# A change to a kernel

A Trainium2 kernel in Tile for eight cores. Each change is traced through the code before it is run; then its result is given, and at the end why.

## The inputs

From the reference program:

~~~python
D_MODEL = 2048
BATCH = 1
SEQ = 512
DEPTH = 1
D_SSM = D_MODEL // 2
D_ATT = D_MODEL - D_SSM
SSM_HEADDIM = 64
SSM_HEADS = D_SSM // SSM_HEADDIM
SSM_GROUPS = 2
SSM_HPG = SSM_HEADS // SSM_GROUPS
SSM_STATE = 128
CONV_WIDTH = 4
CHUNK = 128
D_CONV = D_SSM + 2 * SSM_GROUPS * SSM_STATE
ATT_HEADDIM = 64
ATT_HEADS = D_ATT // ATT_HEADDIM
ATT_KV_HEADS = 2
ATT_QPK = ATT_HEADS // ATT_KV_HEADS
WINDOW = 128
D_KV = ATT_KV_HEADS * ATT_HEADDIM
PEER_HEADS = 8
PEER_KEYS = 128
PEER_EXPERTS = PEER_KEYS * PEER_KEYS
PEER_TOPK = 16
PEER_QDIM = 256
PEER_HALF = PEER_QDIM // 2
PEER_TOKEN_BLOCK = 128
N_MOD = 6
ALPHA = (2.0 * DEPTH) ** 0.25
BETA = (8.0 * DEPTH) ** -0.25
EPS = 1e-5
SPLIT_IDX = (D_SSM,
             D_SSM + D_CONV,
             D_SSM + D_CONV + SSM_HEADS,
             D_SSM + D_CONV + SSM_HEADS + D_ATT,
             D_SSM + D_CONV + SSM_HEADS + D_ATT + D_KV)
D_IN = SPLIT_IDX[-1] + D_KV
kernel_name = "hybrid_ssd_swa_peer_deepnorm_adaln"
~~~

The reference program's inputs, by name, type and shape, before any split over the cores:

~~~text
x: bfloat16 [1, 512, 2048]
c: bfloat16 [1, 2048]
w_ada: bfloat16 [1, 2048, 12288]
b_ada: bfloat16 [1, 12288]
w_in: bfloat16 [1, 2048, 3856]
conv_w: bfloat16 [1, 4, 1536]
conv_b: bfloat16 [1, 1536]
dt_bias: bfloat16 [1, 16]
a_log: bfloat16 [1, 16]
d_skip: bfloat16 [1, 16]
ssm_norm_g: bfloat16 [1, 1024]
attn_sinks: bfloat16 [1, 16]
attn_norm_g: bfloat16 [1, 1024]
w_out: bfloat16 [1, 2048, 2048]
ln1_g: bfloat16 [1, 2048]
ln1_b: bfloat16 [1, 2048]
peer_w_q: bfloat16 [1, 2048, 2048]
peer_sub_keys: bfloat16 [1, 8, 2, 128, 128]
peer_u: bfloat16 [1, 16384, 2048]
peer_v: bfloat16 [1, 16384, 2048]
ln2_g: bfloat16 [1, 2048]
ln2_b: bfloat16 [1, 2048]
~~~

## The kernel

This version passes the check below. Parts that the changes do not touch are left out, as marked.

~~~python
from concourse import mybir
import concourse.bass as bass
from concourse.masks import make_identity
BF = mybir.dt.bfloat16
F32 = mybir.dt.float32
U32 = mybir.dt.uint32
A = mybir.AluOpType
AF = mybir.ActivationFunctionType
AX = mybir.AxisListType
PSUM = bass.MemoryType.PSUM
GROUPS = [list(range(8))]
ALPHA = 2.0 ** 0.25
EPS = 1e-5
NEG = -1.0e30
ds = bass.ds
def input_shard_spec():
    every = ("core_a", "core_b", "hbm")
    return {
        "peer_u": (None, every, None),
        "peer_v": (None, every, None),
        "peer_w_q": (None, None, every),
        "peer_sub_keys": (None, every, None, None, None),
    }
def kernel(tc, ins, outs):
# ... lines 25 to 27 left out
    V, S, T, PO = nc.vector, nc.scalar, nc.tensor, nc.gpsimd
    out = outs[0][0]
    def exchange(dst, src, **kw):
        with tc.collective(replica_groups=GROUPS, shared_outs=[dst], sems=1) as cc:
            (sem,) = cc.sems
            inc = cc.remote_dma_broadcast_einops(dst, src, remote_sem=sem, **kw)
            cc.wait_inc(sem, inc, acquire=[dst])
    from contextlib import ExitStack
    root = ExitStack()
    with root:
        const = root.enter_context(tc.tile_pool(name="const", bufs=1))
        big = root.enter_context(tc.tile_pool(name="big", bufs=1))
        wst = root.enter_context(tc.tile_pool(name="wst", bufs=3))
        pmm = root.enter_context(tc.tile_pool(name="pmm", bufs=3, space=PSUM))
        ptp = root.enter_context(tc.tile_pool(name="ptp", bufs=1, space=PSUM))
        put = root.enter_context(tc.tile_pool(name="put", bufs=2, space=PSUM))
        psm = root.enter_context(tc.tile_pool(name="psm", bufs=2, space=PSUM))
        def mm():
            return pmm.tile([128, 512], F32, name="mm", tag="mm")
        def tp():
            return ptp.tile([128, 1024], BF, name="tp", tag="tp")
        def ut():
            return put.tile([128, 1024], BF, name="ut", tag="ut")
        def sm():
            return psm.tile([128, 512], F32, name="sm", tag="sm")
        bulk = []
        def load2(dst, src):
            for k in (0, 8):
                load(dst[:, k:k + 8], src[:, k:k + 8])
        def load(dst, src, depth=2):
            d = nc.sync.dma_start(out=dst, in_=src)
            if len(bulk) >= depth:
                tc.add_manual_dep(d.ins, bulk[-depth].ins.name, mybir.DependencyInfo(mybir.DependencyClass.Sync, mybir.DependencyReason.DATA), reason="few loads in flight")
            bulk.append(d)
        c_sb = const.tile([128, 16], BF, name="c_sb")
        nc.sync.dma_start(out=c_sb[:], in_=ins["c"][0].rearrange("(p k) -> p k", k=16))
        wada = ins["w_ada"][0].rearrange("(p k) n -> p k n", k=16)
        def load_wada(j):
            t = wst.tile([128, 16, 256], BF, name="wa", tag="wa")
            load2(t[:], wada[:, :, ds(pid * 256 + j * 2048, 256)])
            return t
        brow = const.tile([32, 128], BF, name="brow")
        S.dma_start(out=brow[:], in_=ins["b_ada"][0, 0:4096].rearrange("(a b) -> a b", b=128))
        vrow = const.tile([76, 128], BF, name="vrow")
        S.dma_start(out=vrow[0:48, :], in_=ins["conv_w"][0].rearrange("w (b f) -> (w b) f", f=128))
        S.dma_start(out=vrow[48:60, :], in_=ins["conv_b"][0].rearrange("(b f) -> b f", f=128))
        S.dma_start(out=vrow[60:68, :], in_=ins["ssm_norm_g"][0].rearrange("(b f) -> b f", f=128))
        S.dma_start(out=vrow[68:76, :], in_=ins["attn_norm_g"][0].rearrange("(b f) -> b f", f=128))
        wa = [load_wada(0)]
        rows8 = const.tile([8, 8, 256], BF, name="rows8")
# ... lines 78 to 82 left out
        xp = [big.tile([128, 2, 2048], BF, name=f"xp{h}", tag=f"xp{h}") for h in range(2)]
# ... lines 84 to 86 left out
        wi = [big.tile([128, 16, 128], BF, name=f"wi{j}", tag=f"wi{j}") for j in range(4)]
        OZ, OX, OSH, OD, OQ = 0, 1024, 2048, 2560, 2576
# ... lines 89 to 92 left out
        wdt = const.tile([128, 16, 2], BF, name="wdt")
        nc.sync.dma_start(out=wdt[:], in_=win[:, :, ds(pid * 2 + OD, 2)])
        head2 = const.tile([128, 3, 2], BF, name="head2")
        for j, n in enumerate(("dt_bias", "a_log", "attn_sinks")):
            nc.sync.dma_start(out=head2[:, j, :], in_=ins[n][:, ds(pid * 2, 2)].to_broadcast([128, 2]))
        dsk = const.tile([128, 1], BF, name="dsk")
# ... lines 99 to 101 left out
        uT = [big.tile([128, 16, 128], BF, name=f"uT{e}", tag=f"u{e}") for e in range(16)]
        u_in = ins["peer_u"][0]
        def load_u(*es):
            for e in es:
                load(uT[e][:].rearrange("p k e -> p (k e)"), u_in[e * 128:(e + 1) * 128, :])
        ident = const.tile([128, 128], BF, name="ident")
        make_identity(nc, ident[:])
        tri = const.tile([128, 128], F32, name="tri")
        PO.memset(tri[:], 1.0)
        PO.affine_select(out=tri[:], in_=tri[:], pattern=[[1, 128]], compare_op=A.is_ge, fill=0.0, base=0, channel_multiplier=-1)
        cmask = const.tile([128, 128], BF, name="cmask")
        PO.memset(cmask[:], 0.0)
        PO.affine_select(out=cmask[:], in_=cmask[:], pattern=[[1, 128]], compare_op=A.is_ge, fill=NEG, base=0, channel_multiplier=-1)
        band = const.tile([128, 256], BF, name="band")
        PO.memset(band[:], 0.0)
        PO.affine_select(out=band[:, 0:128], in_=band[:, 0:128], pattern=[[1, 128]], compare_op=A.is_gt, fill=NEG, base=0, channel_multiplier=-1)
        PO.affine_select(out=band[:, 128:256], in_=band[:, 128:256], pattern=[[-1, 128]], compare_op=A.is_ge, fill=NEG, base=0, channel_multiplier=1)
        exp8 = const.tile([8, 128], BF, name="exp8")
        PO.memset(exp8[:], 1.0)
        PO.affine_select(out=exp8[:], in_=exp8[:], pattern=[[1, 128]], compare_op=A.is_ge, fill=0.0, base=0, channel_multiplier=-16)
        PO.affine_select(out=exp8[:], in_=exp8[:], pattern=[[-1, 128]], compare_op=A.is_ge, fill=0.0, base=15, channel_multiplier=16)
        q16 = const.tile([128, 16], F32, name="q16")
        V.tensor_reduce(out=q16[:], in_=ident[:].rearrange("p (r q) -> p q r", q=16), axis=AX.X, op=A.add)
        zfold = const.tile([128, 240], BF, name="zfold")
        V.memset(zfold[:], 0.0)
        V.tensor_copy(out=zfold[:, 112:128], in_=q16[:])
        bsum = const.tile([128, 8, 16], F32, name="bsum")
        V.tensor_scalar(out=bsum[:], in0=q16[:].unsqueeze(1).to_broadcast([128, 8, 16]), scalar1=1.0 / 2048, scalar2=None, op0=A.mult)
        ones = const.tile([128, 1], BF, name="ones")
        V.memset(ones[:], 1.0)
        epsc = const.tile([128, 1], F32, name="epsc")
        V.memset(epsc[:], EPS)
        onesf = const.tile([128, 128], F32, name="onesf")
        V.memset(onesf[:], 1.0)
        onesq = const.tile([128, 128], BF, name="onesq")
        V.memset(onesq[:], 1.0)
        negs = const.tile([128, 128], BF, name="negs")
        V.memset(negs[:], NEG)
        nbsum = const.tile([128, 128], F32, name="nbsum")
        V.tensor_scalar(out=nbsum[:], in0=bsum[:].rearrange("p a b -> p (a b)"), scalar1=-1.0, scalar2=None, op0=A.mult)
        mhalf = const.tile([128, 8], F32, name="mhalf")
        V.memset(mhalf[:], -0.5)
        x_own = const.tile([128, 4, 256], BF, name="x_own")
        lnv = const.tile([128, 4, 256], F32, name="lnv")
        modr = const.tile([128, 4, 256], F32, name="modr")
        keysT = const.tile([128, 2, 128], BF, name="keysT")
        u1s = const.tile([128, 4, 256], F32, name="u1s")
        rn = const.tile([128, 4, 4], F32, name="rn")
        front = ExitStack()
        mid = root.enter_context(tc.tile_pool(name="mid", bufs=1))
        midt = root.enter_context(tc.tile_pool(name="midt", bufs=2))
        fp = front.enter_context(tc.tile_pool(name="front", bufs=1))
        ft = front.enter_context(tc.tile_pool(name="ftmp", bufs=2))
        kraw = fp.tile([128, 2, 128], BF, name="kraw")
# ... lines 156 to 160 left out
        wo = wst.tile([128, 2, 2048], BF, name="wo", tag="wa")
        for j in (4, 5):
            t = big.tile([128, 16, 256], BF, name="wax", tag=f"xp{j - 4}")
# ... lines 164 to 172 left out
        selk = fp.tile([128, 2, 64], BF, name="selk")
        for h in range(2):
            V.tensor_copy(out=selk[:, h, :], in_=ident[:, ds(grp * 64, 64)])
        def proj(j):
            p = mm()
            for k in range(16):
                T.matmul(p[:], lhsT=wi[j][:, k, :], rhs=hT[:, k, :], start=(k == 0), stop=(k == 15))
            return p
        pre = [fp.tile([128, 515], BF, name=f"pre{j}", tag=f"pre{j}") for j in range(3)]
        for j in range(3):
            PO.memset(pre[j][:, 0:3], 0.0)
        diagw = fp.tile([128, 12, 128], BF, name="diagw")
        def make_diag(j):
            for w in range(4 * j, 4 * j + 4):
                V.tensor_scalar(out=diagw[:, w, :], in0=ident[:], scalar1=cols[:, w:w + 1], scalar2=None, op0=A.mult)
        conv = {}
        def do_conv(j, nm):
            p2 = mm()
            for w in range(4):
                T.matmul(p2[:], lhsT=diagw[:, 4 * j + w, :], rhs=pre[j][:, w:w + 512], start=(w == 0), stop=(w == 3))
            t = fp.tile([128, 512], BF, name=f"cv{nm}")
            S.activation(out=t[:], in_=p2[:], func=AF.Silu, bias=cols[:, 12 + j:13 + j])
            conv[nm] = t
        def run(*gens):
            gens = list(gens)
            while gens:
                for g in list(gens):
                    if next(g, "end") == "end":
                        gens.remove(g)
        def take(g, n):
            for _ in range(n):
                next(g, None)
                yield
        fill_on = ["v", "s"]
        def u_filler():
            for e in range(16):
                for b in range(2):
                    pt = ut()
                    for k in range(8):
                        T.transpose(pt[:, k * 128:k * 128 + 128], uT[e][:, b * 8 + k, :], ident[:])
                    o = uT[e][:, b * 8:b * 8 + 8, :].rearrange("p k e -> p (k e)")
                    if fill_on[(2 * e + b) % len(fill_on)] == "v":
                        V.tensor_copy(out=o, in_=pt[:])
                    else:
                        S.copy(out=o, in_=pt[:])
                    yield
        def warm(n):
            p = mm()
            for _ in range(n):
                T.matmul(p[:], lhsT=ident[:], rhs=wo[:, 0, 0:512], start=True, stop=True)
        def expand_rows():
            for j in range(4):
                p = ptp.tile([128, 512], F32, name="tpf", tag="tp") if j == 0 else mm()
                T.matmul(p[:, 0:256], lhsT=exp8[:], rhs=rows8[:, j, :], start=True, stop=True)
                T.matmul(p[:, 256:512], lhsT=exp8[:], rhs=rows8[:, 4 + j, :], start=True, stop=True)
                V.tensor_copy(out=lnv[:, j, :], in_=p[:, 0:256])
                V.tensor_copy(out=modr[:, j, :], in_=p[:, 256:512])
        def mods():
            m2c = fp.tile([128, 8], F32, name="m2c")
            mhl = fp.tile([128, 2, 8], BF, name="mhl")
            for part in range(2):
                pc2 = put.tile([128, 512], F32, name="utf", tag="ut")
                for c in range(4):
                    j, h = 2 + 2 * part + c // 2, c % 2
                    for k in range(16):
                        T.matmul(pc2[:, c:c + 1], lhsT=wa[j][:, k, h * 128:h * 128 + 128], rhs=sc[:, k:k + 1], start=(k == 0), stop=(k == 15))
                V.tensor_copy(out=m2c[:, 4 * part:4 * part + 4], in_=pc2[:, 0:4])
                yield
            V.tensor_copy(out=mhl[:, 0], in_=m2c[:])
            V.tensor_tensor(out=mhl[:, 1], in0=m2c[:], in1=mhl[:, 0], op=A.subtract)
            mod2 = big.tile([16, 4, 256], F32, name="mod2", tag="wi2")
            for b in range(2):
                p = sm()
                for c in range(4):
                    for w in range(2):
                        T.matmul(p[0:16, c * 128:c * 128 + 128], lhsT=mhl[:, w, 4 * b + c:4 * b + c + 1].to_broadcast([128, 16]), rhs=ident[:], start=(w == 0), stop=(w == 1))
                S.copy(out=mod2[:, 2 * b:2 * b + 2, :].rearrange("p j f -> p (j f)"), in_=p[0:16, :])
                yield
            pt = tp()
            for c in range(2):
                T.transpose(pt[:, c * 128:c * 128 + 128], kraw[:, c, :], ident[:])
            V.tensor_copy(out=keysT[:].rearrange("p c n -> p (c n)"), in_=pt[:, 0:256])
            modx = big.tile([128, 4, 256], F32, name="modx", tag="recv")
            exchange(modx[:], mod2[:], repeat="R q j f -> S (R q) j f")
            yield
            for j in range(4):
                V.tensor_tensor(out=modr[:, j], in0=modr[:, j], in1=modx[:, j], op=A.add)
            V.scalar_tensor_tensor(out=G2[:], in0=modr[:, 2, :], scalar=1.0, in1=lnv[:, 0, :], op0=A.add, op1=A.mult)
            V.scalar_tensor_tensor(out=B2[:], in0=modr[:, 2, :], scalar=1.0, in1=lnv[:, 1, :], op0=A.add, op1=A.mult)
            V.tensor_tensor(out=B2[:], in0=B2[:], in1=modr[:, 1, :], op=A.add)
            V.tensor_scalar(out=lnv[:, 0:2, :], in0=lnv[:, 0:2, :], scalar1=ALPHA, scalar2=None, op0=A.mult)
        G2 = const.tile([128, 256], F32, name="G2")
        B2 = const.tile([128, 256], F32, name="B2")
        zs = fp.tile([128, 512], F32, name="zs")
        yg = mid.tile([128, 2, 512], BF, name="yg")
        sq = fp.tile([128, 2, 512], BF, name="sq")
        dtb = fp.tile([128, 4, 2], F32, name="dtb")
        zc = fp.tile([128, 1], F32, name="zc")
        edec = big.tile([128, 2, 8, 128], BF, name="edec", tag="wi0")
        st = {}
        ebc, dec = edec[:, 0], edec[:, 1]
        def small(name, n):
            return fp.tile([128, n], F32, name=name)
        def ssm_dt():
# ... lines 277 to 279 left out
            V.tensor_scalar(out=absx[:, 8:10], in0=head2[:, 1, :], scalar1=-1.0, scalar2=None, op0=A.mult)
            S.activation(out=ex[:], in_=absx[:], func=AF.Exp, scale=-1.0, bias=zc[:])
            S.activation(out=lx[:], in_=ex[:, 0:8], func=AF.Ln, bias=1.0)
            dt = fp.tile([128, 4, 2], F32, name="dt")
            av = fp.tile([128, 4, 2], F32, name="av")
            st.update(dt=dt, av8=av[:].rearrange("p c h -> p (c h)"))
            yield
            V.scalar_tensor_tensor(out=dt[:].rearrange("p c h -> p (c h)"), in0=dt8, scalar=0.0, in1=lx[:], op0=A.max, op1=A.add)
            V.scalar_tensor_tensor(out=av[:], in0=dt[:], scalar=-1.0, in1=ex[:, 8:10].unsqueeze(1).to_broadcast([128, 4, 2]), op0=A.mult, op1=A.mult)
            st["pac"] = pac = sm()
            T.matmul(pac[:, 0:8], lhsT=tri[:], rhs=st["av8"], start=True, stop=True)
            T.matmul(pac[:, 8:16], lhsT=onesf[:], rhs=st["av8"], start=True, stop=True)
            yield
            acum, nacum = small("acum", 16), small("nacum", 8)
            dte, dtx = small("dte", 8), small("dtx", 16)
            st.update(nacum=nacum, dtx=dtx)
            V.tensor_copy(out=acum[:], in_=pac[:, 0:16])
            V.tensor_tensor(out=dte[:], in0=acum[:, 8:16], in1=acum[:, 0:8], op=A.subtract)
            S.activation(out=dtx[:, 8:16], in_=acum[:, 8:16], func=AF.Exp)
            S.activation(out=dtx[:, 0:8], in_=dte[:], func=AF.Exp)
            V.tensor_scalar(out=nacum[:], in0=acum[:, 0:8], scalar1=-1.0, scalar2=None, op0=A.mult)
        def ssm_tokens():
            st["pt"] = pt = tp()
            for c in range(4):
                T.transpose(pt[:, c * 128:c * 128 + 128], conv["xs"][:, c * 128:c * 128 + 128], ident[:])
                T.transpose(pt[:, 512 + c * 128:512 + c * 128 + 128], conv["B"][:, c * 128:c * 128 + 128], ident[:])
        def ssm_tokens_out():
            st["Btok"] = fp.tile([128, 4, 128], BF, name="Btok", tag="shr")
            V.tensor_copy(out=st["Btok"][:].rearrange("p c n -> p (c n)"), in_=st["pt"][:, 512:1024])
            st["xdt"] = fp.tile([128, 8, 64], BF, name="xdt")
            V.tensor_tensor(out=st["xdt"][:], in0=st["pt"][:, 0:512].rearrange("p (a f) -> p a f", f=64), in1=st["dt"][:].rearrange("p c h -> p (c h)").unsqueeze(2).to_broadcast([128, 8, 64]), op=A.mult)
        def ssm_decay(half):
            av8 = st["av8"]
            pb, pm = mm(), sm()
            pbv = pb[:].rearrange("p (a l) -> p a l", a=4)
            pmv = pm[:].rearrange("p (a l) -> p a l", a=4)
            for b in range(4):
                ch = half * 4 + b
                T.matmul(pbv[:, b, :], lhsT=av8[:, ch:ch + 1].to_broadcast([128, 128]), rhs=tri[:], start=True, stop=True)
            for b in range(4):
                ch = half * 4 + b
                T.matmul(pmv[:, b, :], lhsT=av8[:, ch:ch + 1].to_broadcast([128, 128]), rhs=tri[:], start=True, stop=False)
                T.matmul(pmv[:, b, :], lhsT=ident[:], rhs=cmask[:], start=False, stop=True)
            yield
            S.activation(out=ebc[:, half * 4:half * 4 + 4, :], in_=pbv[:, :, :], func=AF.Exp)
            for b in range(4):
                ch = half * 4 + b
                S.activation(out=dec[:, ch, :], in_=pmv[:, b, :], func=AF.Exp, bias=st["nacum"][:, ch:ch + 1])
        def ssm_cb():
            st["pcb"] = pcb = put.tile([128, 512], F32, name="utf", tag="ut")
            for c in range(4):
                T.matmul(pcb[:, c * 128:c * 128 + 128], lhsT=conv["B"][:, c * 128:c * 128 + 128], rhs=conv["C"][:, c * 128:c * 128 + 128], start=True, stop=True)
        def ssm_states():
            xde = fp.tile([128, 8, 64], BF, name="xde", tag="pre0")
            V.tensor_tensor(out=xde[:], in0=st["xdt"][:], in1=st["dtx"][:, 0:8].unsqueeze(2).to_broadcast([128, 8, 64]), op=A.mult)
            st["pst"] = pst = ptp.tile([128, 512], F32, name="tpf", tag="tp")
            for c in range(3):
                T.matmul(pst[:, c * 128:c * 128 + 128], lhsT=st["Btok"][:, c, :], rhs=xde[:, 2 * c:2 * c + 2, :].rearrange("p h f -> p (h f)"), start=True, stop=True)
        def by_head(t, h):
            return t.rearrange("p (c h) l -> p h c l", h=2)[:, h]
        def ssm_scale(t, src):
            for h in range(2):
                V.tensor_tensor(out=by_head(t, h), in0=by_head(t, h), in1=src[:].rearrange("p (c l) -> p c l", c=4), op=A.mult)
        def ssm_scan():
            hst = fp.tile([128, 3, 128], F32, name="hst")
            st["prevb"] = prevb = fp.tile([128, 3, 128], BF, name="prevb")
            pst, eend = st["pst"], st["dtx"][:, 8:16]
            V.tensor_copy(out=hst[:, 0, :], in_=pst[:, 0:128])
            for c in range(1, 3):
                for h in range(2):
                    V.scalar_tensor_tensor(out=hst[:, c, h * 64:h * 64 + 64], in0=hst[:, c - 1, h * 64:h * 64 + 64], scalar=eend[:, 2 * c + h:2 * c + h + 1], in1=pst[:, c * 128 + h * 64:c * 128 + h * 64 + 64], op0=A.mult, op1=A.add)
            V.tensor_copy(out=prevb[:], in_=hst[:])
        def ssm_y():
            st["py"] = py = mm()
            for c in range(4):
                for h in range(2):
                    o = py[h * 64:h * 64 + 64, c * 128:c * 128 + 128]
                    T.matmul(o, lhsT=st["xdt"][:, 2 * c + h, :], rhs=dec[:, 2 * c + h, :], start=True, stop=(c == 0))
                    if c:
                        T.matmul(o, lhsT=st["prevb"][:, c - 1, h * 64:h * 64 + 64], rhs=ebc[:, 2 * c + h, :], start=False, stop=True)
        def ssm_out():
            st["y2"] = y2 = fp.tile([128, 512], F32, name="y2")
            V.scalar_tensor_tensor(out=y2[:], in0=conv["xs"][:], scalar=st["dskf"][:], in1=st["py"][:], op0=A.mult, op1=A.add)
            V.tensor_tensor(out=y2[:], in0=y2[:], in1=zs[:], op=A.mult)
            V.tensor_scalar(out=yg[:, 0, :], in0=y2[:], scalar1=cols[:, 15:16], scalar2=None, op0=A.mult)
        pexp = big.tile([128, 8, 256], BF, name="pexp", tag="wi1")
        den, es, rden, sink = small("den", 8), small("es", 8), small("rden", 8), small("sink", 2)
        nm8 = fp.tile([128, 2, 4], F32, name="nm8")
        def att_scores(np_):
            ps = [mm(), mm()]
            pv2 = [p[:].rearrange("p (n s) -> p n s", n=2) for p in ps]
            for nn in range(2):
                n = 2 * np_ + nn
                lo = 128 if n == 0 else 0
                k0 = 0 if n == 0 else (n - 1) * 128
                for h in range(2):
                    T.matmul(pv2[h][:, nn, lo:256], lhsT=qT[h * 64:h * 64 + 64, n * 128:n * 128 + 128], rhs=kT[h * 64:h * 64 + 64, k0:n * 128 + 128], start=True, stop=False)
                for h in range(2):
                    T.matmul(pv2[h][:, nn, lo:256], lhsT=ident[:], rhs=band[:, lo:256], start=False, stop=True)
                    if n == 0:
                        T.matmul(pv2[h][:, nn, 0:128], lhsT=ident[:], rhs=negs[:], start=True, stop=True)
            yield
            for h in range(2):
                mx = ft.tile([128, 2], F32, name="mx", tag="mx")
                V.tensor_reduce(out=mx[:], in_=pv2[h], axis=AX.X, op=A.max)
                V.tensor_scalar(out=nm8[:, h, 2 * np_:2 * np_ + 2], in0=mx[:], scalar1=sink[:, h:h + 1], scalar2=-1.0, op0=A.max, op1=A.mult)
            yield
            for h in range(2):
                for nn in range(2):
                    n = 2 * np_ + nn
                    S.activation(out=pexp[:, 2 * n + h, :], in_=pv2[h][:, nn, :], func=AF.Exp, bias=nm8[:, h, n:n + 1], accum_out=den[:, 2 * n + h:2 * n + h + 1])
        def att_den():
            V.tensor_tensor(out=es[:].rearrange("p (n h) -> p n h", h=2), in0=nm8[:].rearrange("p h n -> p n h"), in1=sink[:].unsqueeze(1).to_broadcast([128, 4, 2]), op=A.add)
            S.activation(out=es[:], in_=es[:], func=AF.Exp)
            yield
            V.tensor_tensor(out=den[:], in0=den[:], in1=es[:], op=A.add)
            V.reciprocal(out=rden[:], in_=den[:])
        def att_diag():
            st["dg"] = dg = diagw[:, 0:8, :]
            for b in (0, 4):
                V.tensor_tensor(out=dg[:, b:b + 4], in0=ident[:].unsqueeze(1).to_broadcast([128, 4, 128]), in1=rden[:, b:b + 4].unsqueeze(2).to_broadcast([128, 4, 128]), op=A.mult)
        def att_values(n, po):
            pt = ptp.tile([128, 512], F32, name="tpf", tag="tp") if n % 2 == 0 else sm()
            ptv = pt[:].rearrange("p (h s t) -> p h s t", h=2, s=2)
            s0 = 1 if n == 0 else 0
            for h in range(2):
                for s in range(s0, 2):
                    T.matmul(ptv[:, h, s, :], lhsT=pexp[:, 2 * n + h, s * 128:s * 128 + 128], rhs=st["dg"][:, 2 * n + h, :], start=True, stop=True)
            yield
            pT = ft.tile([128, 2, 2, 128], BF, name="pT", tag="pT")
            S.copy(out=pT[:, :, s0:2, :], in_=ptv[:, :, s0:2, :])
            yield
            for h in range(2):
                for s in range(s0, 2):
                    T.matmul(po[h * 64:h * 64 + 64, n * 128:n * 128 + 128], lhsT=vtok[:, n - 1 + s, :], rhs=pT[:, h, s, :], start=(s == s0), stop=(s == 1))
        def att_out(po):
            S.activation(out=sq[:, 0, :], in_=st["y2"][:], func=AF.Square)
            S.activation(out=sq[:, 1, :], in_=po[:], func=AF.Square)
            V.tensor_scalar(out=yg[:, 1, :], in0=po[:], scalar1=cols[:, 16:17], scalar2=None, op0=A.mult)
        wq = wst.tile([128, 16, 256], BF, name="wq", tag="wa")
        load2(wq[:], ins["peer_w_q"][0].rearrange("(k p) n -> p k n", p=128))
        manual = {mybir.EngineType.PE, mybir.EngineType.DVE, mybir.EngineType.Activation}
        fill = u_filler()
        with tc.manual_schedule(engines=manual):
            sc = const.tile([128, 16], BF, name="sc")
            S.activation(out=sc[:], in_=c_sb[:], func=AF.Silu)
            pc = sm()
            for j in range(2):
                for h in range(2):
                    for k in range(16):
                        T.matmul(pc[:, 2 * j + h:2 * j + h + 1], lhsT=wa[j][:, k, h * 128:h * 128 + 128], rhs=sc[:, k:k + 1], start=(k == 0), stop=(k == 15))
            m1 = fp.tile([128, 4], F32, name="m1")
            V.tensor_copy(out=m1[:], in_=pc[:, 0:4])
            m1all = fp.tile([128, 8, 4], F32, name="m1all")
            exchange(m1all[:], m1[:], repeat="R p f -> S p R f")
            pt = tp()
            T.transpose(pt[:, 0:32], brow[:], ident[0:32, 0:32])
            bcol = fp.tile([128, 32], F32, name="bcol")
            V.tensor_copy(out=bcol[:], in_=pt[:, 0:32])
            mcol = fp.tile([128, 2, 16], F32, name="mcol")
            V.tensor_tensor(out=mcol[:].rearrange("p j (r h) -> p j r h", h=2), in0=m1all[:].rearrange("p r (j h) -> p j r h", h=2), in1=bcol[:].rearrange("p (j r h) -> p j r h", j=2, h=2), op=A.add)
            V.tensor_scalar(out=mcol[:, 1, :], in0=mcol[:, 1, :], scalar1=1.0, scalar2=None, op0=A.add)
            hT = big.tile([128, 16, 512], BF, name="hT", tag="hT")
            xbanks = [(put, "ut"), (put, "ut"), (pmm, "mm"), (pmm, "mm"), (psm, "sm"), (psm, "sm"), (ptp, "tp"), (pmm, "mm")]
            for tpair in range(2):
                for k4 in range(4):
                    pool, tag = xbanks[4 * tpair + k4]
                    pt = pool.tile([128, 1024], BF, name="xt", tag=tag)
                    for b in range(4):
                        for i in range(2):
                            T.transpose(pt[:, b * 256 + i * 128:b * 256 + i * 128 + 128], xp[tpair][:, i, (4 * k4 + b) * 128:(4 * k4 + b + 1) * 128], ident[:])
                    for b in range(4):
                        kk = 4 * k4 + b
                        o, src = hT[:, kk, tpair * 256:tpair * 256 + 256], pt[:, b * 256:b * 256 + 256]
                        if (4 * tpair + k4) in (0, 2, 4, 5, 7):
                            V.tensor_scalar(out=o, in0=src, scalar1=mcol[:, 1, kk:kk + 1], scalar2=mcol[:, 0, kk:kk + 1], op0=A.mult, op1=A.add)
                        else:
                            S.activation(out=o, in_=src, func=AF.Identity, scale=mcol[:, 1, kk:kk + 1], bias=mcol[:, 0, kk:kk + 1])
            p = mm()
            for t in range(2):
                for k in range(16):
                    T.matmul(p[:, t * 256:t * 256 + 256], lhsT=wi[0][:, k, :], rhs=hT[:, k, t * 256:t * 256 + 256], start=(k == 0), stop=(k == 15))
            shr = fp.tile([128, 512], BF, name="shr", tag="shr")
            V.tensor_copy(out=shr[:], in_=p[:])
            recv = big.tile([128, 8, 512], BF, name="recv", tag="recv")
            exchange(recv[:], shr[:], repeat="R p f -> S p R f")
            pt = tp()
            T.transpose(pt[:, 0:76], vrow[:], ident[0:76, 0:76])
            vcol = fp.tile([128, 76], F32, name="vcol")
            V.tensor_copy(out=vcol[:], in_=pt[:, 0:76])
            cols = mid.tile([128, 17], F32, name="cols")
            taps = vcol[:, 0:48].rearrange("p (w b) -> p w b", b=12)
            for j, off in ((0, pid), (1, grp + 8), (2, grp + 10)):
                V.tensor_copy(out=cols[:, 4 * j:4 * j + 4].unsqueeze(2), in_=taps[:, :, ds(off, 1)])
                V.tensor_copy(out=cols[:, 12 + j:13 + j], in_=vcol[:, ds(off + 48, 1)])
            V.tensor_copy(out=cols[:, 15:16], in_=vcol[:, ds(pid + 60, 1)])
# ... lines 476 to 478 left out
            S.copy(out=pre[0][:, 3:515], in_=p[:])
            pd = sm()
            for i in range(4):
                for k in range(16):
                    T.matmul(pd[:, i * 2:i * 2 + 2], lhsT=hT[:, k, i * 128:i * 128 + 128], rhs=wdt[:, k, :], start=(k == 0), stop=(k == 15))
            V.tensor_tensor(out=dtb[:], in0=pd[:, 0:8].rearrange("p (i f) -> p i f", f=2), in1=head2[:, 0:1, :].to_broadcast([128, 4, 2]), op=A.add)
            make_diag(1)
            make_diag(2)
            do_conv(0, "xs")
            pz = proj(2)
            S.activation(out=zs[:], in_=pz[:], func=AF.Silu)
            V.tensor_copy(out=pre[1][:, 3:515].unsqueeze(1), in_=recv[:, ds(grp, 1), :])
            V.tensor_copy(out=pre[2][:, 3:515].unsqueeze(1), in_=recv[:, ds(grp + 2, 1), :])
            do_conv(1, "B")
            do_conv(2, "C")
            S.preload_act_table_set("natural_log_exp_and_others")
            V.tensor_scalar(out=zc[:], in0=conv["C"][:, 0:1], scalar1=0.0, scalar2=None, op0=A.mult)
            p = mm()
            T.matmul(p[:], lhsT=selk[:].rearrange("p a b -> p (a b)"), rhs=recv[:, 4, :], start=True, stop=True)
            kT = fp.tile([128, 512], BF, name="kT")
            V.tensor_copy(out=kT[:], in_=p[:])
            p = sm()
            for i in range(4):
                T.matmul(p[:, i * 64:i * 64 + 64], lhsT=recv[:, 5, i * 128:i * 128 + 128], rhs=selk[:, 0, :], start=True, stop=True)
            vtok = fp.tile([128, 4, 64], BF, name="vtok")
            V.tensor_copy(out=vtok[:].rearrange("p i f -> p (i f)"), in_=p[:, 0:256])
            st["dskf"] = small("dskf", 1)
            V.tensor_copy(out=st["dskf"][:], in_=dsk[:])
            V.tensor_scalar(out=sink[:], in0=head2[:, 2, :], scalar1=zc[:], scalar2=None, op0=A.add)
            gdt = ssm_dt()
            next(gdt)
            ssm_tokens()
            h0, h1 = ssm_decay(0), ssm_decay(1)
            s0, s1 = att_scores(0), att_scores(1)
            modg = mods()
            pq = mm()
            for k in range(8):
                T.matmul(pq[:], lhsT=wi[3][:, k, :], rhs=hT[:, k, :], start=(k == 0), stop=False)
            next(gdt)
            next(h0)
            next(h1)
            run(gdt)
            run(h0)
            run(h1)
            ssm_tokens_out()
            for k in range(8, 16):
                T.matmul(pq[:], lhsT=wi[3][:, k, :], rhs=hT[:, k, :], start=False, stop=(k == 15))
            qT = fp.tile([128, 512], BF, name="qT")
            V.tensor_scalar(out=qT[:], in0=pq[:], scalar1=0.125, scalar2=None, op0=A.mult)
            next(s0)
            ssm_states()
            ssm_cb()
            next(s0)
            next(s1)
            run(s0)
            ssm_scan()
            next(s1)
            next(modg)
            ssm_scale(dec, st["pcb"])
            ssm_scale(ebc, conv["C"])
            run(s1)
            ssm_y()
            gden = att_den()
            next(gden)
            run(gden)
            att_diag()
            fill_on[:] = ["s"]
            run(take(fill, 2))
            ssm_out()
            po = mm()
            v = [att_values(n, po) for n in range(4)]
            next(v[0])
            next(v[0])
            next(v[1])
            next(v[1])
            run(v[0])
            next(v[2])
            next(v[2])
            run(v[1])
            next(v[3])
            next(v[3])
            run(v[2])
            run(v[3])
            att_out(po)
            pss = sm()
            for a in range(2):
                for i in range(4):
                    T.matmul(pss[:, a * 4 + i:a * 4 + i + 1], lhsT=sq[:, a, i * 128:i * 128 + 128], rhs=ones[:], start=True, stop=True)
            ssq = mid.tile([128, 8], F32, name="ssq")
            V.tensor_copy(out=ssq[:], in_=pss[:, 0:8])
            ssall = mid.tile([128, 8, 8], F32, name="ssall")
            exchange(ssall[:], ssq[:], repeat="R p f -> S p R f")
            fill_on[:] = ["s"]
            next(modg)
            expand_rows()
            next(modg)
            next(modg)
            next(modg)
            run(take(fill, 1))
            warm(4)
            sst = mid.tile([128, 8], F32, name="sst")
            V.tensor_reduce(out=sst[:], in_=ssall[:].rearrange("p r v -> p v r"), axis=AX.X, op=A.add)
            rr = mid.tile([128, 8], F32, name="rr")
            S.activation(out=rr[:], in_=sst[:], func=AF.Ln, scale=1.0 / 1024, bias=epsc[:])
            S.activation(out=rr[:], in_=rr[:], func=AF.Exp, scale=-0.5)
            rdg = big.tile([128, 2, 2, 2, 128], BF, name="rdg", tag="wi1")
            rrv = rr[:].rearrange("p (a h i) -> p h a i", a=2, h=2)
            for hf in range(2):
                for a in range(2):
                    V.tensor_tensor(out=rdg[:, hf, a], in0=ident[:].unsqueeze(1).to_broadcast([128, 2, 128]), in1=rrv[:, hf, a].unsqueeze(2).to_broadcast([128, 2, 128]), op=A.mult)
                p = sm()
                T.matmul(p[:], lhsT=onesq[:], rhs=rdg[:, hf].rearrange("p a i t -> p (a i t)"), start=True, stop=True)
                ygv = yg[:, :, hf * 256:hf * 256 + 256]
                V.tensor_tensor(out=ygv, in0=ygv, in1=p[:].rearrange("p (a t) -> p a t", a=2), op=A.mult)
        front.close()
        back = ExitStack()
        bp = back.enter_context(tc.tile_pool(name="back", bufs=1))
        bt = back.enter_context(tc.tile_pool(name="btmp", bufs=2))
        iotaN = bp.tile([128, 128, 16], BF, name="iotaN")
        iota16 = bp.tile([128, 16, 16], BF, name="iota16")
        pows = []
        def fold(p, src, dcs=range(8)):
            for dc in dcs:
                T.matmul(p[:, 0:256], lhsT=zfold[:, 112 - 16 * dc:240 - 16 * dc], rhs=src[:, dc * 256:dc * 256 + 256], start=(dc == 0), stop=(dc == 7))
        def moments(pool, u, stat, rn, tag, on_act=False):
            junk = pool.tile([128, 256], BF, name="junk" + tag, tag="junk" + tag)
            S.activation(out=junk[:], in_=u, func=AF.Square, accum_out=stat[:, 1:2])
            yield
            p = sm()
            T.matmul(p[:, 0:1], lhsT=nbsum[:], rhs=stat[:, 0:1], start=True, stop=True)
            T.matmul(p[:, 1:3], lhsT=bsum[:].rearrange("p a b -> p (a b)"), rhs=stat[:, 0:2], start=True, stop=True)
            V.tensor_copy(out=rn[:, 1:4], in_=p[:, 0:3])
            var = pool.tile([128, 1], F32, name="var" + tag, tag="var" + tag)
            V.scalar_tensor_tensor(out=var[:], in0=rn[:, 2:3], scalar=rn[:, 1:2], in1=rn[:, 3:4], op0=A.mult, op1=A.add)
            V.tensor_scalar(out=var[:], in0=var[:], scalar1=0.0, scalar2=EPS, op0=A.max, op1=A.add)
            if on_act:
                S.activation(out=var[:], in_=var[:], func=AF.Ln)
                pows.append(S.activation(out=rn[:, 0:1], in_=var[:], func=AF.Exp, scale=-0.5))
            else:
                PO.tensor_tensor(out=rn[:, 0:1], in0=var[:], in1=mhalf[:, 0:1], op=A.pow)
        yrp = [big.tile([128, 2, 2048], BF, name=f"yr{hf}", tag=f"xp{hf}") for hf in range(2)]
        h2m = [const.tile([128, 16, 32], BF, name=f"h2m{hf}") for hf in range(2)]
        ysp = big.tile([128, 4, 2048], BF, name="ysp", tag="hT")
        def out_proj(i):
            ys = ysp[:, i]
            for d in range(4):
                p = mm()
                for a in range(2):
                    T.matmul(p[:], lhsT=yg[:, a, i * 128:i * 128 + 128], rhs=wo[:, a, d * 512:d * 512 + 512], start=(a == 0), stop=(a == 1))
                if d % 2 == 0 and i != 2:
                    V.tensor_copy(out=ys[:, d * 512:d * 512 + 512], in_=p[:])
                else:
                    S.copy(out=ys[:, d * 512:d * 512 + 512], in_=p[:])
                if d < 3:
                    yield
        def norm1(i):
            p = tpn()
            fold(p, yrp[i // 2][:, i % 2])
            yield
            g = midt.tile([128, 256], F32, name="g", tag="g")
            V.tensor_tensor(out=g[:], in0=p[:, 0:256], in1=modr[:, 0, :], op=A.mult)
            u1 = u1s[:, i, :]
            stat = midt.tile([128, 2], F32, name="stat", tag="stat")
            V.scalar_tensor_tensor(out=u1, in0=x_own[:, i, :], scalar=ALPHA, in1=g[:], op0=A.mult, op1=A.add, accum_out=stat[:, 0:1])
            for _ in moments(midt, u1, stat, rn[:, i, :], "a", True):
                yield
            hh = midt.tile([128, 256], F32, name="hh", tag="hh")
            V.scalar_tensor_tensor(out=hh[:], in0=u1, scalar=rn[:, i, 1:2], in1=G2[:], op0=A.add, op1=A.mult)
            yield
            hb = midt.tile([128, 256], BF, name="hb", tag="hb")
            V.scalar_tensor_tensor(out=hb[:], in0=hh[:], scalar=rn[:, i, 0:1], in1=B2[:], op0=A.mult, op1=A.add)
            yield
            pt = tp()
            for h in range(2):
                T.transpose(pt[:, h * 128:h * 128 + 128], hb[:, h * 128:h * 128 + 128], ident[:])
            h2v = h2m[i // 2][:].rearrange("p (dc h) (i q) -> p dc h i q", h=2, i=2)
            V.tensor_copy(out=h2v[:, :, :, i % 2, :], in_=pt[:, 0:256].rearrange("p (h dc q) -> p dc h q", h=2, dc=8))
        def tpn():
            return pmm.tile([128, 512], F32, name="mm", tag="mm")
        h2 = big.tile([128, 2, 8, 512], BF, name="h2", tag="hT")
        def share_h2(hf):
            exchange(h2[:, hf], h2m[hf][:].rearrange("p k t -> p (k t)"), repeat="R p f -> S p R f")
        h2k = [h2[:, hf].rearrange("p r (k t) -> p k r t", t=32) for hf in range(2)]
        def query(hf, res):
            qs = bp.tile([128, 2, 2, 8, 16], BF, name=f"qs{hf}")
            res.append(qs)
            p = mm()
            for c in range(2):
                for k in range(16):
                    T.matmul(p[:, c * 256:c * 256 + 256], lhsT=wq[:, k, c * 128:c * 128 + 128], rhs=h2k[hf][:, k], start=(k == 0), stop=(k == 15))
                S.copy(out=qs[:, c].rearrange("p i r q -> p r i q"), in_=p[:, c * 256:c * 256 + 256].rearrange("p (r i q) -> p r i q", r=8, i=2))
                yield
        def scores(hf, qs):
            scs = bt.tile([128, 2, 2, 128], F32, name="scs", tag="scs")
            p = put.tile([128, 512], F32, name="ut", tag="ut")
            for i in range(2):
                for c in range(2):
                    T.matmul(p[:, (2 * i + c) * 128:(2 * i + c) * 128 + 128], lhsT=qs[:, c, i].rearrange("p r q -> p (r q)"), rhs=keysT[:, c, :], start=True, stop=True)
            S.copy(out=scs[:].rearrange("p i c n -> p (i c n)"), in_=p[:])
            return scs
        def routing(scs):
            val = bt.tile([128, 2, 2, 16], F32, name="val", tag="val")
            idx = bt.tile([128, 2, 2, 16], U32, name="idx", tag="idx")
            wrk = bt.tile([128, 2, 2, 128], F32, name="wrk", tag="wrk")
# ... lines 683 to 689 left out
            idf = bt.tile([128, 4, 16], BF, name="idf", tag="idf")
            V.tensor_copy(out=idf[:], in_=idx[:].rearrange("p i c k -> p (i c) k"))
            cand = bt.tile([128, 2, 16, 16], F32, name="cand", tag="scs")
            V.tensor_tensor(out=cand[:], in0=val[:, :, 0, :].unsqueeze(3).to_broadcast([128, 2, 16, 16]), in1=val[:, :, 1, :].unsqueeze(2).to_broadcast([128, 2, 16, 16]), op=A.add)
            best = bt.tile([128, 2, 16], F32, name="best", tag="best")
            pos = bt.tile([128, 2, 16], U32, name="pos", tag="pos")
            cw2 = bt.tile([128, 2, 256], F32, name="cw2", tag="wrk")
# ... lines 697 to 703 left out
            dif = bt.tile([128, 2, 16], F32, name="dif", tag="dif")
            V.tensor_tensor(out=dif[:], in0=best[:], in1=best[:, :, 0:1].to_broadcast([128, 2, 16]), op=A.subtract)
            ab = bt.tile([128, 2, 2, 16], U32, name="ab", tag="ab")
            V.tensor_scalar(out=ab[:, :, 0, :], in0=pos[:], scalar1=4, scalar2=None, op0=A.logical_shift_right)
            V.tensor_scalar(out=ab[:, :, 1, :], in0=pos[:], scalar1=15, scalar2=None, op0=A.bitwise_and)
            abf = bt.tile([128, 4, 16], BF, name="abf", tag="abf")
            V.tensor_copy(out=abf[:], in_=ab[:].rearrange("p i c k -> p (i c) k"))
            pay = bt.tile([128, 2, 3, 16], BF, name="pay", tag="pay")
            eq = bt.tile([128, 4, 16, 16], BF, name="eq", tag="scs")
# ... lines 713 to 718 left out
            ew = bt.tile([128, 2, 16], F32, name="ew", tag="ew")
            S.activation(out=ew[:], in_=dif[:], func=AF.Exp)
            zsum = bt.tile([128, 2], F32, name="zsum", tag="zsum")
# ... lines 722 to 725 left out
        def send_routes(pay):
            pt = tp()
            for v in range(6):
                T.transpose(pt[0:16, v * 128:v * 128 + 128], pay[:, v // 3, v % 3, :], ident[:])
            rs = bt.tile([16, 6, 128], BF, name="rs", tag="rs")
            S.copy(out=rs[:].rearrange("p v t -> p (v t)"), in_=pt[0:16, 0:768])
            rv = bt.tile([128, 6, 16], BF, name="rv", tag="rv")
            exchange(rv[:], rs[:], rearrange="R k v (S q) -> S (R k) v q")
            return rv
        def one_hots(rv):
            res = []
            for i in range(2):
                oab = wst.tile([128, 2, 128, 16], BF, name="oab", tag="wa")
                oa, ob = oab[:, 0], oab[:, 1]
                V.tensor_tensor(out=oa, in0=iotaN[:], in1=rv[:, 3 * i:3 * i + 1, :].to_broadcast([128, 128, 16]), op=A.is_equal)
                V.tensor_tensor(out=ob, in0=iotaN[:], in1=rv[:, 3 * i + 1:3 * i + 2, :].to_broadcast([128, 128, 16]), op=A.is_equal)
                V.tensor_tensor(out=ob, in0=ob, in1=rv[:, 3 * i + 2:3 * i + 3, :].to_broadcast([128, 128, 16]), op=A.mult)
                res.append((oa, ob))
            return res
        GT = [None, None]
        def gates(hf, hots):
            gs = big.tile([128, 2, 128, 16], BF, name="gs", tag="recv")
# ... lines 748 to 759 left out
            gt = big.tile([128, 2, 8, 256], BF, name=f"gt{hf}", tag=f"xp{hf}")
            exchange(gt[:], gs[:].rearrange("p i (s l) q -> p i s (l q)", s=8), rearrange="R j a S f -> S j a R f")
            GT[hf] = gt
        ga = [big.tile([128, 2, 4, 256], BF, name=f"ga{w}", tag=f"wi{w}") for w in range(4)]
        def activations(hf, es):
            for e2 in es:
                p = mm()
                for b in range(2):
                    e = 2 * e2 + b
                    for k in range(16):
                        T.matmul(p[:, b * 256:b * 256 + 256], lhsT=uT[e][:, k, :], rhs=h2k[hf][:, k], start=(k == 0), stop=(k == 15))
                        if k == 7 or (k == 15 and b == 0):
                            yield
                S.activation(out=ga[e2 // 2][:, hf, 2 * (e2 % 2):2 * (e2 % 2) + 2, :], in_=p[:].rearrange("p (b t) -> p b t", b=2), func=AF.Gelu)
                yield
        with tc.manual_schedule(engines=manual):
# ... lines 776 to 786 left out
            n = [norm1(i) for i in range(4)]
            def hop(*ks):
                for k in ks:
                    next(n[k], None)
# ... lines 791 to 812 left out
            tc.add_manual_dep(it.ins, pows[3].ins.name, mybir.DependencyInfo(mybir.DependencyClass.Sync, mybir.DependencyReason.DATA), reason="after the norms")
            it = PO.iota(iota16[:], pattern=[[0, 16], [1, 16]], base=0, channel_multiplier=0, allow_small_or_imprecise_dtypes=True)
            tc.add_manual_dep(it.ins, pows[3].ins.name, mybir.DependencyInfo(mybir.DependencyClass.Sync, mybir.DependencyReason.DATA), reason="after the norms")
            late = len(bulk)
            load_u(12, 13, 14, 15)
            for d in bulk[late:]:
                tc.add_manual_dep(d.ins, pows[3].ins.name, mybir.DependencyInfo(mybir.DependencyClass.Sync, mybir.DependencyReason.DATA), reason="after the exchanges")
# ... lines 820 to 849 left out
        for e in range(16):
            t = big.tile([128, 2048], BF, name=f"v{e}", tag=f"u{e}")
            nc.sync.dma_start(out=t[:], in_=ins["peer_v"][0][e * 128:(e + 1) * 128, :])
            vt.append(t)
        oal = big.tile([128, 4, 2048], BF, name="oal", tag="hT")
        yx2 = big.tile([128, 2, 2048], BF, name="yx2", tag="recv")
        def weights(i):
            hf, il = i // 2, i % 2
            wy = wst.tile([128, 2, 2048], BF, name="wy", tag="wa")
            W = wy[:, 0].rearrange("p (e t) -> p e t", e=16)
            gtv = GT[hf][:, il].rearrange("p r (l q) -> p l r q", q=16)
            for b in range(4):
                gav = ga[b][:, hf].rearrange("p e (r i q) -> p i e r q", r=8, i=2)[:, il]
                V.tensor_tensor(out=W[:, b * 4:b * 4 + 4].rearrange("p e (r q) -> p e r q", r=8), in0=gav, in1=gtv[:, b * 4:b * 4 + 4], op=A.mult)
            return W, wy[:, 1]
        def norm2(i):
# ... lines 866 to 869 left out
            g = bt.tile([128, 256], F32, name="g3", tag="scs")
            V.tensor_tensor(out=g[:], in0=p[:, 0:256], in1=modr[:, 3, :], op=A.mult)
            u2 = bt.tile([128, 256], F32, name="u2", tag="wrk")
            stat = bt.tile([128, 2], F32, name="stat2", tag="stat2")
            V.scalar_tensor_tensor(out=u2[:], in0=g[:], scalar=1.0, in1=u1s[:, i, :], op0=A.mult, op1=A.add, accum_out=stat[:, 0:1])
            rb = bt.tile([128, 4], F32, name="rb", tag="rb")
# ... lines 876 to 878 left out
            ob2 = bt.tile([128, 256], BF, name="ob2", tag="ob2")
# ... lines 880 to 909 left out
~~~

## The check

Each version is built for the chip and then run in the instruction-level simulator with its race detector on. The run must end, and the outputs must be finite and agree with the reference within bounds. A version can fail by a data race, a semaphore race, a deadlock, NaN or inf, wrong values, a read of memory that it has not written, or a refusal by the build. The simulator fills memory that was never written with NaN and refuses most reads of bytes that still belong to an earlier tile. Tile gives a tile its slot at its first write; tiles of one tag take their slots in the order in which the code first writes them, while other ready work may be reordered; a deadlock over slots is found when the kernel is built. The race detector takes semaphore waits and drains, with what follows from them, as order. Queue order serves between TensorE's matmuls and transposes, except in the row-tile case below; on another engine it does not order a compute instruction's write after an earlier compute instruction's read, whatever the distance. It also counts as data races, when nothing orders them, two engines on one PSUM bank and 32-partition quadrant, reads included; two matmuls from different row tiles of one tiling mode into one bank and quadrant; and two Pool instructions in which different Q7 cores both read or both write the same 16 partitions, the cores being counted from each operand's start partition. A wait on an engine's compute instruction covers its earlier compute instructions. Most reads of SBUF or PSUM bytes last written under another tensor's name are refused, padding included.

## Change 1, to the kernel above

~~~diff
--- before.py
+++ after.py
@@ -237,9 +237,10 @@
                     for k in range(16):
                         T.matmul(pc2[:, c:c + 1], lhsT=wa[j][:, k, h * 128:h * 128 + 128], rhs=sc[:, k:k + 1], start=(k == 0), stop=(k == 15))
                 V.tensor_copy(out=m2c[:, 4 * part:4 * part + 4], in_=pc2[:, 0:4])
+                if part == 1:
+                    V.tensor_copy(out=mhl[:, 0], in_=m2c[:])
+                    V.tensor_tensor(out=mhl[:, 1], in0=m2c[:], in1=mhl[:, 0], op=A.subtract)
                 yield
-            V.tensor_copy(out=mhl[:, 0], in_=m2c[:])
-            V.tensor_tensor(out=mhl[:, 1], in0=m2c[:], in1=mhl[:, 0], op=A.subtract)
             mod2 = big.tile([16, 4, 256], F32, name="mod2", tag="wi2")
             for b in range(2):
                 p = sm()
@@ -310,21 +311,17 @@
             V.tensor_tensor(out=st["xdt"][:], in0=st["pt"][:, 0:512].rearrange("p (a f) -> p a f", f=64), in1=st["dt"][:].rearrange("p c h -> p (c h)").unsqueeze(2).to_broadcast([128, 8, 64]), op=A.mult)
         def ssm_decay(half):
             av8 = st["av8"]
-            pb, pm = mm(), sm()
+            pb = mm()
             pbv = pb[:].rearrange("p (a l) -> p a l", a=4)
-            pmv = pm[:].rearrange("p (a l) -> p a l", a=4)
             for b in range(4):
                 ch = half * 4 + b
-                T.matmul(pbv[:, b, :], lhsT=av8[:, ch:ch + 1].to_broadcast([128, 128]), rhs=tri[:], start=True, stop=True)
+                T.matmul(pbv[:, b, :], lhsT=av8[:, ch:ch + 1].to_broadcast([128, 128]), rhs=tri[:], start=(b == 0), stop=True, skip_group_check=True)
+            yield
+            S.activation(out=ebc[:, half * 4:half * 4 + 4, :], in_=pbv[:, :, :], func=AF.Exp)
+            T.matmul(pbv[:, :, :], lhsT=ident[:], rhs=cmask[:].unsqueeze(1).to_broadcast([128, 4, 128]), start=False, stop=True, skip_group_check=True)
             for b in range(4):
                 ch = half * 4 + b
-                T.matmul(pmv[:, b, :], lhsT=av8[:, ch:ch + 1].to_broadcast([128, 128]), rhs=tri[:], start=True, stop=False)
-                T.matmul(pmv[:, b, :], lhsT=ident[:], rhs=cmask[:], start=False, stop=True)
-            yield
-            S.activation(out=ebc[:, half * 4:half * 4 + 4, :], in_=pbv[:, :, :], func=AF.Exp)
-            for b in range(4):
-                ch = half * 4 + b
-                S.activation(out=dec[:, ch, :], in_=pmv[:, b, :], func=AF.Exp, bias=st["nacum"][:, ch:ch + 1])
+                S.activation(out=dec[:, ch, :], in_=pbv[:, b, :], func=AF.Exp, bias=st["nacum"][:, ch:ch + 1])
         def ssm_cb():
             st["pcb"] = pcb = put.tile([128, 512], F32, name="utf", tag="ut")
             for c in range(4):
@@ -512,17 +509,20 @@
             s0, s1 = att_scores(0), att_scores(1)
             modg = mods()
             pq = mm()
-            for k in range(8):
-                T.matmul(pq[:], lhsT=wi[3][:, k, :], rhs=hT[:, k, :], start=(k == 0), stop=False)
+            def qproj(ks):
+                for k in ks:
+                    T.matmul(pq[:], lhsT=wi[3][:, k, :], rhs=hT[:, k, :], start=(k == 0), stop=(k == 15))
+            qproj(range(8))
             next(gdt)
             next(h0)
+            run(gdt)
+            qproj(range(8, 11))
+            run(h0)
             next(h1)
-            run(gdt)
-            run(h0)
+            qproj(range(11, 14))
             run(h1)
             ssm_tokens_out()
-            for k in range(8, 16):
-                T.matmul(pq[:], lhsT=wi[3][:, k, :], rhs=hT[:, k, :], start=False, stop=(k == 15))
+            qproj(range(14, 16))
             qT = fp.tile([128, 512], BF, name="qT")
             V.tensor_scalar(out=qT[:], in0=pq[:], scalar1=0.125, scalar2=None, op0=A.mult)
             next(s0)
@@ -543,8 +543,9 @@
             run(gden)
             att_diag()
             fill_on[:] = ["s"]
-            run(take(fill, 2))
             ssm_out()
+            next(modg)
+            run(take(fill, 1))
             po = mm()
             v = [att_values(n, po) for n in range(4)]
             next(v[0])
@@ -569,7 +570,6 @@
             ssall = mid.tile([128, 8, 8], F32, name="ssall")
             exchange(ssall[:], ssq[:], repeat="R p f -> S p R f")
             fill_on[:] = ["s"]
-            next(modg)
             expand_rows()
             next(modg)
             next(modg)
~~~

### Trace

1. The hunks in order.
 (a) `mods`: the `mhl` copy and subtract move inside the loop under `if part == 1`, before that part's `yield`; buffers `m2c`, `mhl`.
 (b) `ssm_decay`: `pm` (tag `sm`) is gone; one bank `pb` (tag `mm`) holds unmasked sums, is read into `ebc`, receives the mask by a 512-column matmul, and is read again into `dec`.
 (c) The `pq` projection becomes `qproj`, split as 8, 3, 3 and 2 trips, and `h0` and `h1` run one after the other.
 (d) `run(take(fill, 2))` becomes `next(modg)` and `run(take(fill, 1))`, after `ssm_out()`; tag `ut`.
 (e) A `next(modg)` before `expand_rows()` is removed.

2. Hunk (a). `mhl` is allocated at the top of the generator, so the name exists. Trip part 0 writes `m2c[:, 0:4]` and skips the branch. Trip part 1 writes `m2c[:, 4:8]`, then copies all eight columns into `mhl[:, 0]` and subtracts into `mhl[:, 1]`. All eight columns are written by then. The first reader is the `T.matmul` with `lhsT=mhl[:, w, ...]` in the next stage, later in code. The dtypes and operands are the old ones, all in SBUF. Tile records the DVE-to-DVE and DVE-to-PE dependencies, so nothing here is unordered.

3. Hunk (b), written bits. Is it sound that `b` = 1, 2, 3 use `start=False`? `pb` is [128, 512] F32, 2048 bytes, exactly one bank. At b=0 the output is columns 0-127 with M=128, so all four quadrants are written. The Trainium skill's PSUM page says that a first matmul clears the bits of the whole 2 KiB bank over the written quadrants. Columns 128-511 are therefore clear. b=1 finds its bits clear at 128-255, overwrites and sets; b=3 does so at 384-511. The old content of the slot is never added. The groups use disjoint columns, which is that page's stated idiom.

4. The mask matmul has `start=False` over all 512 columns. Every column's bit is set by then, so it adds. ScalarE's read in between does not change bits. Output `pbv` is [128, 4, 128], the moving operand is `cmask` broadcast to [128, 4, 128] with step 0 in the middle, N=512, and `ident` is bf16 [128, 128]. Both inputs are in SBUF and the partition dimension stays first. 512 columns meets the one-bank limit. `ident.T @ cmask` gives `cmask` in each block, so the value is sum plus mask, as in the old `pmv`. With 0 in the kept cells the sum is unchanged; with -1e30 the Exp is 0. `ebc` must lack the mask: its activation comes before the mask matmul in code.

5. Can the mask matmul overtake the `ebc` read? The chain on one tile is PE write, ACT read of 512 columns, PE write, ACT reads by block. Tile tracks write-after-read and read-after-write on `pb`, so PE waits on ACT and ACT then waits on PE. Bank sharing between the engines is thereby serial too. For a cycle: the ACT queue holds gdt's two Exps, `ebc`, then four `dec`. The PE queue holds `pac`, `pb`, qproj 8-10, the mask. `ebc` needs only PE work ahead of the mask, and `dec` only the mask. There is no cycle.

6. Generators in hunk (c). First `next(gdt)` stops after `st.update(dt, av8)`. The second writes `dt` and `av`, issues the `pac` matmuls and stops. `next(h0)` then reads `av8`, already written. `run(gdt)` makes `nacum`, stored in `st` before `run(h0)` reads `st["nacum"]`. `next(h1)` and `run(h1)` come after that. Every name precedes its read. `ssm_tokens_out` needs `dt` and `pt`, both earlier.

7. `qproj` covers 0-7, 8-10, 11-13, 14-15: sixteen trips, each once. Start is true only at k=0, stop only at k=15. `pq` sits in another bank than `pb`, so b=0's clear in `pb` cannot touch its bits. `qT` follows k=15.

8. Slots of `mm` (3): `pq`, h0's `pb`, h1's `pb`. The next takers are `att_scores(0)`'s two tiles, in the slots of `pq` and h0's `pb`. `pq` ends at `qT`, issued before `next(s0)`; h0's last reader is its `dec`. Removing two `sm` tiles only frees slots: `pac` is released by `acum`, then come the tiles of `att_values`, `pss` and `mods`. No demand grew.

9. Hunks (d) and (e), `modg` count. Before: one call, then after the exchange one, `expand_rows`, three; five in all. After: one, one moved earlier, then three; still five. Stage contents: part 0, part 1, b=0, b=1, keys plus exchange. The last stage reads `modr` and `lnv` after `expand_rows`, whose place relative to the remaining calls holds. The order of exchanges (`ssall`, then `modx`) is unchanged on every core.

10. Does the earlier part 1 wait on something later? It reads `wa[4]`, `wa[5]`, by the visible allocation the `wax` tiles on tags `xp0` and `xp1`; their appends and loads are left out. The `xp` readers are the early transposes. Those loads are allocated ahead of the `wq` load in code, and `wq`'s likely earlier slot holders are read no later than part 0. No printed line makes the loads depend on part 1 or later work. Slots of `ut` (2): `pcb`, part 0's `pc2`, part 1's `pc2`, filler. Part 1 and the filler take `pcb`'s slot, last read by `ssm_scale(dec, ...)`, and part 0's, read by its `m2c` copy, both earlier. Closed.

11. The filler total before the second block falls from 3 to 2 of 32. If the later code took a fixed number, one half of `uT` would stay untransposed and give wrong values. The consuming lines (791-812 and 820-849) are left out, so this stays unknown; no printed line shows a fixed count. The index `(2 * e + b) % len(fill_on)` works for any progress.

12. `skip_group_check=True` is a builder argument absent from the printed code; the Trainium skill does not say what it does. Its name fits reopening a closed group, and by the bits the matmul is sound.

13. Weighing: the riskiest new access is the mask matmul writing the bank that ACT has just read. Tile's dependency on `pb` closes it, and the clear by `start=(b == 0)` over the whole bank makes the sums right. The remaining doubt is the unseen filler consumption. The forecast is a pass.

Verdict before the run: it passes the check (chance of passing: 82 in 100).

### Result

The version passed the check.

## Why change 1 passed

A near version produced NaN or inf:

~~~text
concourse.bass_interp.WorkerFailure: Worker process crashed during simulation: 5 (exit code 1), 7 (exit code 1)
Worker 5 raised bass_rust.NonfiniteError: dt.float32@mm_737_set+256:[[512, 128], [1, 128]]_acted has 55 nonfinite elements, 0.335693359375%
(The other workers' errors are in this exception's `raised`, and on stderr.)
~~~

From that version to this one:

~~~diff
--- before.py
+++ after.py
@@ -316,5 +316,5 @@
             for b in range(4):
                 ch = half * 4 + b
-                T.matmul(pbv[:, b, :], lhsT=av8[:, ch:ch + 1].to_broadcast([128, 128]), rhs=tri[:], start=True, stop=True)
+                T.matmul(pbv[:, b, :], lhsT=av8[:, ch:ch + 1].to_broadcast([128, 128]), rhs=tri[:], start=(b == 0), stop=True, skip_group_check=True)
             yield
             S.activation(out=ebc[:, half * 4:half * 4 + 4, :], in_=pbv[:, :, :], func=AF.Exp)
~~~

The riskiest place is `ssm_decay`, where one bank now serves both reads. Each `pb` is [128, 512] F32, one 2 KiB bank. The line `start=(b == 0)` clears the bits once; blocks 1 to 3 find theirs clear, overwrite and set them. By the mask matmul, `start=False` over all 512 columns, every bit is set, so the mask is added. The deciding rule is the Trainium skill's PSUM page: a first matmul clears bits, not data, over the whole bank in the written quadrants, and a later matmul adds only where the bit is set.

The near version had `start=True` in every block. Block 3's start left only columns 384-511 set. The data of blocks 0-2 stayed, so `ebc` was still right, but the mask then replaced their sums. `dec` there became Exp(0 + `nacum`) in the kept cells, and the Exp of minus a negative running sum can overflow. The message fits: a `mm` tensor, offset 256, 128 columns is block 2 if the offset counts elements, and 55 of 16384 is the printed 0.3357%. The message prints only `_acted`, but the count fits the `dec` Exp: `nacum` grows with the partition, row s keeps 128 - s cells, and the last ten rows keep 10 + 9 + ... + 1 = 55.

The `ebc` read comes before the mask matmul in code, and Tile's dependency on `pb` keeps that order.

The trace in hindsight. Steps 3 and 4 decided it: one clear for the bank, then a mask that adds everywhere. Step 2 is false in calling the `T.matmul` the first reader of `mhl`: the subtract reads `mhl[:, 0]` before it, and Tile's DVE dependency covers that read. Step 5 is false in "`dec` only the mask": its bias is `st["nacum"]`, so `dec` also needs the DVE write after `pac`. `run(gdt)` issues that before `run(h0)`, so the finding of no cycle stands. Step 9's five calls recount correctly, but the final `modr` additions lie after the fifth `yield` and need a sixth resume, in left-out lines; its "last stage" is therefore not one of the five it lists, whose fifth reads neither `modr` nor `lnv`. Step 10 guessed at the unseen `wax` loads and the earlier holders of `wq`'s slot, and step 11 left open whether unseen code counts filler trips. The pass settles these for the simulator, together with the accepted `skip_group_check=True`. The chip was not run.

To carry over. When matmul groups that share a PSUM bank and quadrants are later added to by one wider `start=False` matmul, check that no matmul after the first in that bank and those quadrants starts with a clear. A start in each block leaves only the last block's bits set.
